# A change to a kernel

A Trainium2 kernel in raw Bass. Each change is traced through the code before it is run; then its result is given, and at the end why.

## The inputs

From the reference program:

~~~python
D_MODEL = 1024
BATCH = 1
SEQ = 256
DEPTH = 2
DEC_BATCH = 1
DEC_SEQ = 512
PAST_LEN = 128
GRID_W = 64
N_MIXERS = 2
EXPAND = 2
BRANCH_WIDTH = EXPAND * D_MODEL
SSD_HEAD_DIM = 64
SSD_HEADS = BRANCH_WIDTH // SSD_HEAD_DIM
SSD_GROUPS = 4
SSD_STATE = 128
SSD_CONV = 5
SSD_CHUNK = 128
SSD_CONV_DIM = BRANCH_WIDTH + 2 * SSD_GROUPS * SSD_STATE
NA_HEAD_DIM = 64
NA_HEADS = BRANCH_WIDTH // NA_HEAD_DIM
NA_KH = 8
NA_KW = 16
MEM_TOKENS = 256
MEM_HEADS = 4
MEM_HEAD_DIM = D_MODEL // MEM_HEADS
MEM_WIDTH = MEM_HEADS * MEM_HEAD_DIM
MIX_WIDTH = BRANCH_WIDTH + MEM_WIDTH
SSD_IN = MIX_WIDTH + SSD_CONV_DIM + 2 * SSD_HEADS + MEM_WIDTH
NA_IN = MIX_WIDTH + 3 * BRANCH_WIDTH + MEM_WIDTH
N_SSD_LAYERS = (DEPTH + 1) // 2
N_NA_LAYERS = DEPTH // 2
EPS = 1e-6
kernel_name = 'hybrid_ssd_natten_memory_encoder'
_drawn_inputs = setup_inputs
def setup_inputs(seed: int = 0) -> dict:
    key = jax.random.key(seed)
    ks = jax.random.split(key, 20)
    f32 = jnp.float32
    def nrm(k, shape, scale):
        return jax.random.normal(k, shape, f32) * scale
    def dt_bias(k):
        dt = jnp.exp(jax.random.uniform(k, (N_SSD_LAYERS, SSD_HEADS), f32,
                                        np.log(1e-3), np.log(1e-1)))
        return dt + jnp.log(-jnp.expm1(-dt))
    def a_log(k):
        return jnp.log(jax.random.uniform(k, (N_SSD_LAYERS, SSD_HEADS), f32, 1.0, 16.0))
    return {
        'x_prompt': nrm(ks[0], (BATCH, SEQ, D_MODEL), 1.0),
        'x_sample': nrm(ks[1], (DEC_BATCH, DEC_SEQ, D_MODEL), 1.0),
        'mem_prompt': nrm(ks[2], (BATCH, MEM_TOKENS, D_MODEL), 1.0),
        'mem_sample': nrm(ks[3], (DEC_BATCH, MEM_TOKENS, D_MODEL), 1.0),
        'pre_g': 1.0 + nrm(ks[4], (DEPTH, D_MODEL), 0.02),
        'post_g': 1.0 + nrm(ks[5], (DEPTH, D_MODEL), 0.02),
        'mem_g': 1.0 + nrm(ks[6], (DEPTH, D_MODEL), 0.02),
        'w_mem_kv': nrm(ks[7], (DEPTH, D_MODEL, 2 * MEM_WIDTH), D_MODEL ** -0.5),
        'w_out': nrm(ks[8], (DEPTH, MIX_WIDTH, D_MODEL), MIX_WIDTH ** -0.5),
        'ssd_w_in': nrm(ks[9], (N_SSD_LAYERS, D_MODEL, SSD_IN), D_MODEL ** -0.5),
        'ssd_conv_w': nrm(ks[10], (N_SSD_LAYERS, SSD_CONV, SSD_CONV_DIM), SSD_CONV ** -0.5),
        'ssd_conv_b': nrm(ks[11], (N_SSD_LAYERS, SSD_CONV_DIM), 0.02),
        'ssd_dt_bias_f': dt_bias(ks[12]),
        'ssd_dt_bias_b': dt_bias(ks[13]),
        'ssd_a_log_f': a_log(ks[14]),
        'ssd_a_log_b': a_log(ks[15]),
        'ssd_d': 1.0 + nrm(ks[16], (N_SSD_LAYERS, SSD_HEADS), 0.02),
        'ssd_norm_g': 1.0 + nrm(ks[17], (N_SSD_LAYERS, BRANCH_WIDTH), 0.02),
        'na_w_in': nrm(ks[18], (N_NA_LAYERS, D_MODEL, NA_IN), D_MODEL ** -0.5),
        'na_rpb': nrm(ks[19], (N_NA_LAYERS, NA_HEADS, 2 * NA_KH - 1, 2 * NA_KW - 1), 0.1),
    }
def setup_inputs(seed=0):
    import zlib
    import numpy as np
    out = dict(_drawn_inputs(seed))
    spreads = {}
    factors = {'mem_g': 8.0, 'ssd_d': 14.027, 'ssd_norm_g': 8.413, 'na_rpb': 22.668}
    for name, (base, spread) in spreads.items():
        noise = np.random.default_rng([zlib.crc32(name.encode()), seed]).standard_normal(out[name].shape)
        drawn = base * np.exp(spread * noise) if base else spread * noise
        out[name] = jnp.asarray(drawn.astype(out[name].dtype))
    for name, factor in factors.items():
        out[name] = (out[name] * factor).astype(out[name].dtype)
    return out
~~~

## The kernel

This version passes the check below. Parts that the changes do not touch are left out, as marked.

~~~python
from contextlib import ExitStack
import concourse.bass as bass
from concourse import mybir
P = 128
D = 1024
KC = D // P
NP_, NS = 256, 512
T = NP_ + NS
NT = T // P
MIX = 3072
INNER = 2048
CONV = 3072
# ... lines 13 to 23 left out
class Count:
    def __init__(self, start=0):
        self.base, self.k, self.start, self.per = 0, start, start, None
    def enter(self, i, per):
        self.at, self.per, self.base = self.k, per, i * per
# ... lines 29 to 36 left out
class Chain:
    def __init__(self, eng, sem, start=0):
        self.eng, self.sem, self.n = eng, sem, Count(start)
    def add(self, ins):
        ins.then_inc(self.sem, 1)
        self.n.next()
        return self.n.value
    def wait(self, value=None):
        self.eng.wait_ge(self.sem, self.n.value if value is None else value)
# ... lines 46 to 48 left out
def encoder_kernel(nc, x_prompt, x_sample, mem_prompt, mem_sample, pre_g, post_g, mem_g, w_mem_kv, w_out,
# ... lines 50 to 52 left out
    with ctx:
        ctx.enter_context(nc.allow_non_contiguous_dma(reason="small constants"))
        def sb(name, shape, dt=F32):
            return ctx.enter_context(nc.sbuf_tensor(name, shape, dt))
        def sem(name):
            return ctx.enter_context(nc.semaphore(name))
# ... lines 59 to 62 left out
        acc = sb("acc", [P, NT, D])
        ident, mask_u, mask_l, ones = (sb(n, [P, P]) for n in ("ident", "mask_u", "mask_l", "ones"))
        eps = sb("eps", [P, 1])
        rssd = sb("rssd", [P, NT])
        NR, TAIL = 25032, 1352
        phases = iter(range(9))
        bank = [ctx.enter_context(nc.psum_tensor(f"bank{i}", [P, 512], F32)) for i in range(8)]
        DB, A = bank[0:2], bank[2:8]
        class Region:
            def __init__(self, phase, size=NR):
                self.at, self.size = 0, size
                self.R = phase.enter_context(nc.sbuf_tensor(f"R{next(phases)}", [P, size], F32))
# ... lines 75 to 94 left out
        raw_landed = [sem("raw_landed0"), sem("raw_landed1")]
        w_ready, unit_done = sem("w_ready"), sem("unit_done")
        half_done, dense_free = sem("half_done"), sem("dense_free")
        out_done, out_added = sem("out_done"), sem("out_added")
        mix_ready = sem("mix_ready")
        passed, constants = sem("passed"), sem("constants")
        dve_c, act_c, pool_c = sem("dve_c"), sem("act_c"), sem("pool_c")
# ... lines 102 to 110 left out
        def load_unit(sp, src, dims):
            s = U["sp"].k % 2
            dst = Wraw[:, s, :].rearrange("p (k c) -> p k c", k=dims)
            sp.wait_ge(w_ready, U["sp"].value + 1)
            settle(sp)
            sp.dma_start(dst, src).then_inc(raw_landed[s], 16)
            U["sp"].next()
        def load_f(sp, w, col):
            load_unit(sp, w.rearrange("(k p) c -> p k c", p=P)[:, :, col], KC)
# ... lines 120 to 123 left out
        def split_unit(pool):
# ... lines 125 to 129 left out
            pool.tensor_scalar(Wh[:, s, :], Wraw[:, s, :], 1.0, 1.0, ALU.mult, ALU.mult).then_inc(pool_c, 1)
# ... lines 131 to 160 left out
        def act_take(act, fns, units=1, between=None):
            u, h, hd = U["act"], HF["act"], HD["act"]
            for n, fn in enumerate(fns):
# ... lines 164 to 172 left out
                fn(DB[h.k % 2]).then_inc(dense_free, 1)
                h.next()
        def take_spans(act, dst, func=ACT.Copy, scale=1.0):
# ... lines 176 to 178 left out
        def pe_out_tiles(pe, tiles, mix=MIXED):
# ... lines 180 to 206 left out
        def dve_out_tiles(dve, half, tiles, then=None, first=False):
            u, o, od = U["dve"], OF["dve"], OD["dve"]
            for i in tiles:
                dst = acc[:, i, half * 512:(half + 1) * 512]
# ... lines 211 to 216 left out
                if first:
                    dve.tensor_copy(dst, A[4 + o.k % 2][:, :]).then_inc(out_added, 1)
                else:
                    dve.tensor_tensor(dst, A[4 + o.k % 2][:, :], dst, ALU.add).then_inc(out_added, 1)
# ... lines 221 to 241 left out
        def setup():
            def sync(sp):
                pass
            def gpsimd(pool):
# ... lines 246 to 250 left out
                c.add(pool.memset(ones[:, :], 1.0))
                c.link(pool.memset(eps[:, :], EPS))
                c.add(pool.affine_select(out=ident[:, :], in_=ident[:, :], compare_op=ALU.not_equal, fill=1.0,
# ... lines 254 to 263 left out
                act.sem_inc(dense_free, 2)
                act.wait_ge(constants, 1)
            def vector(dve):
                dve.sem_inc(out_added, 2)
# ... lines 268 to 275 stand in the diff
                    sem(f"{name}_{x}") for x in ("sums", "roots", "normed", "turned", "hi", "lo"))
            def act_root(self, act, cols):
                act.activation(self.sd[:, cols], self.ss[:, cols], ACT.Sqrt, scale=1.0 / D, bias=eps[:, 0:1])\
                    .then_inc(self.roots, 1)
            def act_sums(self, act, junk, ready=None, then=None, each=False):
                n = len(self.tiles)
                for i, x in enumerate(self.tiles):
                    if ready is not None:
# ... lines 284 to 287 left out
                    if each:
                        act.wait_ge(self.sums, i + 1)
                        self.act_root(act, slice(i, i + 1))
                    if then is not None:
                        then(i)
                if not each:
                    act.wait_ge(self.sums, n)
                    self.act_root(act, slice(0, n))
            def act_turned(self, act, i):
                for half in range(2):
                    act.wait_ge(self.turned, 2 * i + half + 1)
                    k = slice(4 * half, 4 * half + 4)
                    act.activation(self.where(self.H[0], k, i), self.src(i, half), ACT.Copy).then_inc(self.hi, 1)
            def src(self, i, half):
                b = self.banks[(2 * i + half) % len(self.banks)][:, :]
                if self.where.rows is None or self.where.rows(i) is None:
# ... lines 304 to 308 left out
            def dve_roots(self, dve, c):
                n = len(self.tiles)
                dve.wait_ge(self.roots, 1)
                c.link(dve.reciprocal(self.r[:, 0:n], self.sd[:, 0:n]))
# ... lines 313 to 320 stand in the diff
                    dve.wait_ge(self.hi, 2 * i + half + 1)
                    dve.tensor_tensor(self.where(self.H[1], k, i), self.src(i, half),
                                      self.where(self.H[0], k, i).bitcast(F32), ALU.subtract).then_inc(self.lo, 1)
            def pe(self, pe, i):
                pe.wait_ge(self.normed, i + 1)
                n = len(self.banks)
                for half in range(2):
                    if 2 * i + half >= n:
                        pe.wait_ge(self.lo, 2 * i + half - n + 1)
                    for k in range(4):
                        kk = 4 * half + k
                        mm = pe.transpose(self.banks[(2 * i + half) % n][:, k * P:(k + 1) * P],
                                          self.xn[i % 2][:, kk * P:(kk + 1) * P], ident[:, :])
                    mm.then_inc(self.turned, 1)
            def pe_end(self, pe):
                pe.wait_ge(self.lo, 2 * len(self.tiles))
        class Part:
            def __init__(self, sync, gpsimd, scalar, vector, tensor):
                self.sync, self.gpsimd, self.scalar, self.vector, self.tensor = sync, gpsimd, scalar, vector, tensor
        def run_block(*parts):
            with nc.Block() as block:
                @block.sync
                def _(sp):
# ... lines 344 to 346 left out
                def _(pool):
# ... lines 348 to 350 left out
                def _(act):
# ... lines 352 to 354 left out
                def _(dve):
# ... lines 356 to 358 left out
                def _(pe):
# ... lines 360 to 372 left out
        def tensor_at(name, at, shape, dt):
            with ExitStack() as own:
                if at:
                    own.enter_context(nc.sbuf_tensor(name + "_at", [P, at], F32))
                return own.enter_context(nc.sbuf_tensor(name, shape, dt))
        class Next:
            def begins(self, part):
                self.mem_norm, self.load_mem, self.load_mem_gain, self.mem_sums, self.mem_roots = (
                    part.mem_norm, part.load_mem, part.load_mem_gain, part.mem_sums, part.mem_roots)
        class Places:
            def __init__(self, phase):
                self.mix = tensor_at("M_last", 0, [P, 3, T], F32R)
                self.r = Region(phase, NR - 2 * KC * 512)
            def __call__(self, at, *dims):
                self.r.at = at
                return self.r(*dims)
        class ValueBlock:
            def __init__(self, place):
                self.tiles = [place(3840 + 512 * i, 512) for i in range(8)] + [place(9200 + 512 * i, 512) for i in range(2)]
# ... lines 392 to 398 stand in the diff
                              .rearrange("(k p) c -> p k c", p=P), 2)
# ... lines 400 to 406 stand in the diff
                for _ in range(4):
                    U["act"].next()
                for t in range(NT):
                    if t < NT - 1:
# ... lines 411 to 413 left out
                    act.activation(self.tiles[t], self.banks[t][:, :], ACT.Copy).then_inc(self.taken, 1)
# ... lines 415 to 437 left out
        def memory_phase(phase, L, pre=None, place=None, ssd=None):
            w_in = (ssd_w_in if L == 0 else na_w_in)[0]
            q_col, z_col = (S_Q if L == 0 else N_QM), INNER
            wkv = w_mem_kv[L]
            if L == 0:
# ... lines 443 to 445 left out
                small = [r(10) for _ in range(3)]
                nmax, psum_, pinv = r(NT), r(NT), r(NT)
                pre.window(r)
                xn = xx = [r(D), r(D)]
                gain = r(D)
                mem_all = r(4, D)
                mem = [mem_all[:, i, :] for i in range(4)]
            else:
# ... lines 454 to 456 left out
                small = [place(8192 + 10 * i, 10) for i in range(3)]
                nmax, psum_, pinv = (place(8222 + NT * i, NT) for i in range(3))
                mem = [place(o, D) for o in (8240, 9264, 10288, 12864)]
                gain, post_gain = place(2048, D), place(0, D)
                xn, xx = [place(15488, D), place(3072, D)], [place(15488, D), place(11328, D)]
                macc, res = mem[0:2], mem[2:4]
                post = [place(15424 + NT * i, NT) for i in range(3)]
            with ExitStack() as kv_only:
                Mem_h, Mem_l = (kv_only.enter_context(nc.sbuf_tensor(f"Mem_{x}{L}", [P, KC, 512], F32R)) for x in "hl")
            with ExitStack() as heads:
                qm, zm, pT, gated = (heads.enter_context(nc.sbuf_tensor(f"{x}{L}", [P, 2, T], F32))[:, :, :]
                                     for x in ("qm", "zm", "pT", "gated"))
                prob = heads.enter_context(nc.sbuf_tensor(f"prob{L}", [P, NT, 256], F32))
            if L:
                with ExitStack() as after:
                    place.heads = Region(after, 2 * KC * 512 - T)
# ... lines 473 to 479 stand in the diff
                sem(n + x) for x in ("v_done", "v_taken", "scored", "max_ready", "prob_ready", "prob_normed"))
            p_turned, pT_ready, mixed, gate_ready, hi_ready = (
                sem(n + x) for x in ("p_turned", "pT_ready", "mixed", "gate_ready", "hi_ready"))
            stored = sem(n + "stored")
            post_gain_landed, summed, added, post_sums, post_root, post_scaled, x1_stored = (
                sem(n + x) if L else None for x in ("post_gain_landed", "summed", "added", "post_sums", "post_root",
                                                    "post_scaled", "x1_stored"))
            macc_landed, res_landed = ([sem(f"{n}{x}{i}") for i in range(2)] if L else None
                                       for x in ("macc_landed", "res_landed"))
            where = InOrder() if L == 0 else ByColumn()
            def timed(x, q, out):
                if L == 0:
                    return x
                pat = "(r c) -> {} c r" if out else "(c r) -> {} c r"
# ... lines 494 to 504 stand in the diff
            for h in range(4):
                order += [f"z{h}"] * 2
                if h < 3:
                    order += ([] if pre is None else [f"pre{h}"]) + [f"q{h + 1}"]
# ... lines 509 to 512 left out
            order += (["v_block"] * 4 if pre is None else ["pre3"]) + ["out3"] * 2
# ... lines 514 to 516 left out
            V_BANK = [A[4], A[5], DB[k_halves % 2], DB[(k_halves + 1) % 2]]
# ... lines 518 to 521 left out
                return unit0 + order.index(f"out{h}")
            def out_unit(h):
                return out_at(h) + 2 + 2
            if pre is not None:
                pre.scheduled(unit0 + len(order), half0 + halves(order), evicted, scored, mixed, stored)
# ... lines 527 to 534 stand in the diff
                    sp.dma_start(macc[i % 2], macc_dram[i * P:(i + 1) * P, :]).then_inc(macc_landed[i % 2], 16)
                def load_res(i):
                    if i >= 2:
# ... lines 538 to 558 stand in the diff
                        sp.dma_start(post_gain, post_g[0:1, :].broadcast_to([P, D])).then_inc(post_gain_landed, 16)
                    if L == 1 and 3 <= u <= 4:
                        load_macc(2 * u - 4)
                        load_macc(2 * u - 3)
                    if L == 1 and 7 <= u <= 10:
# ... lines 564 to 572 stand in the diff
                                  .rearrange("(k p) c -> p k c", p=P), 2)
                if L == 1:
                    for i in range(NT):
                        sp.wait_ge(added, i + 1)
                    sp.dma_start(x1_dram.rearrange("(i p) c -> p i c", p=P), acc[:, :, :]).then_inc(x1_stored, 16)
                def load_head(h, base):
                    for s in range(2):
                        load_f(sp, w_in, slice(base + h * 256 + s * P, base + h * 256 + (s + 1) * P))
                load_head(0, q_col)
                for h in range(4):
                    load_head(h, z_col)
                    if pre is not None and h == 0:
                        sp.wait_ge(x_norm.turned, 2 * NT)
                        pre.sync(sp, None)
                    if pre is not None and h < 3:
# ... lines 588 to 600 left out
                if L == 0:
# ... lines 602 to 604 left out
                    sp.dma_start(macc_dram.rearrange("(i p) c -> p i c", p=P), acc[:, :, :])\
                        .then_inc(stored, 16)
# ... lines 607 to 610 left out
            def scalar(act):
                if L == 0:
                    act.activation(pinv[:, 0:1], eps[:, 0:1], ACT.Sqrt)
                    def landed(i):
                        if i < 3:
                            act.wait_ge((mem_landed[0], second_landed, mem_landed[1])[i], 16)
# ... lines 617 to 623 left out
                def take_group(u, g):
# ... lines 625 to 631 left out
                    act.activation(kT[:, u, 256 * g:256 * g + 256], DB[h.k % 2][:, 0:256], ACT.Copy)\
                        .then_inc(dense_free, 1)
                    h.next()
                def take_v(half):
                    for _ in range(4):
                        U["act"].next()
                    for i, t in enumerate(V_ORDER[half]):
                        if i < 3:
                            act.wait_ge(v_done, 3 * half + i + 1)
                        else:
                            act.wait_ge(unit_done, U["act"].value + 2)
                        act.activation(v_at[t][half], V_BANK[t][:, :], ACT.Copy)\
                            .then_inc(v_taken, 1)
# ... lines 645 to 652 stand in the diff
                        take_k(u)
                        x_norm.act_turned(act, u - 2)
                    for half in range(2):
                        take_v(half)
                else:
                    ss, sd, _ = post
                    for i in range(NT):
# ... lines 660 to 662 left out
                        act.activation(xx[1], acc[:, i, :], ACT.Square, accum_out=ss[:, i:i + 1]).then_inc(post_sums, 1)
# ... lines 664 to 666 left out
                    act.activation(sd, ss, ACT.Sqrt, scale=1.0 / D, bias=eps[:, 0:1]).then_inc(post_root, 1)
# ... lines 668 to 681 left out
                for h in range(4):
                    if h:
# ... lines 684 to 686 left out
                        act.activation(Mh[:, :, :], gated, ACT.Copy).then_inc(hi_ready, 1)
# ... lines 688 to 709 left out
                    act.activation(pT[:, :, 0:NP_], A[3][:, :].rearrange("p (m t) -> p m t", m=2), ACT.Copy)\
                        .then_inc(pT_ready, 1)
                    for m in range(2):
                        act.wait_ge(p_turned, h * 3 + 2 + m)
                        act.activation(pT[:, m, NP_:T], A[4 + m][:, :], ACT.Copy).then_inc(pT_ready, 1)
                    if h < 3:
                        take_q(h + 1, 1)
                def last_high():
                    act.wait_ge(gate_ready, 12)
                    act.wait_ge(unit_done, out_unit(2))
                    act.activation(Mh[:, :, :], gated, ACT.Copy).then_inc(hi_ready, 1)
                if pre is not None:
# ... lines 722 to 725 left out
                    place.v.scalar(act, 0)
                for _ in range(2):
                    U["act"].next()
            def vector(dve):
                c = chain(dve, "dve")
# ... lines 731 to 737 stand in the diff
                        if i % 2:
# ... lines 739 to 745 stand in the diff
                        if i:
                            x_norm.dve_low(dve, i - 1)
                    x_norm.dve_low(dve, NT - 1)
                else:
                    for i in range(NT):
                        dve.wait_ge(macc_landed[i % 2], 16 * (i // 2 + 1))
                        dve.scalar_tensor_tensor(acc[:, i, :], acc[:, i, :], rssd[:, i:i + 1], macc[i % 2],
                                                 ALU.mult, ALU.add).then_inc(summed, 1)
# ... lines 754 to 756 left out
                    for i in range(NT):
                        dve.scalar_tensor_tensor(acc[:, i, :], acc[:, i, :], post[2][:, i:i + 1], post_gain,
                                                 ALU.mult, ALU.mult).then_inc(post_scaled, 1)
                        dve.wait_ge(res_landed[i % 2], 16 * (i // 2 + 1))
                        dve.wait_ge(post_scaled, i + 1)
                        dve.tensor_tensor(acc[:, i, :], acc[:, i, :], res[i % 2], ALU.add).then_inc(added, 1)
                    x_norm.dve_roots(dve, c)
                    dve.wait_ge(gain_landed, 32)
# ... lines 765 to 769 left out
                dve.wait_ge(x_norm.normed, NT)
                if L == 1:
                    dve.wait_ge(x1_stored, 16)
                for h in range(4):
# ... lines 774 to 794 left out
                    dve.tensor_tensor(timed(gated[:, :, 0:NP_], 0, True),
                                      timed(A[0][:, :].rearrange("p (f t) -> p f t", f=2), 0, False),
                                      timed(zm[:, :, 0:NP_], 0, False), ALU.mult).then_inc(gate_ready, 1)
                    for f in range(2):
                        dve.wait_ge(mixed, h * 3 + 2 + f)
                        dve.tensor_tensor(timed(gated[:, f, NP_:T], 1, True), timed(A[1 + f][:, :], 1, False),
                                          timed(zm[:, f, NP_:T], 1, False), ALU.mult).then_inc(gate_ready, 1)
# ... lines 802 to 804 left out
                    if pre is not None:
                        pre.vector(dve, h, "low")
                U["dve"].k = out_at(3)
                for half in range(2):
# ... lines 809 to 815 stand in the diff
                else:
                    mem_norm.pe_end(pe)
                def keys_by_group():
                    w, h = U["pe"], HF["pe"]
                    for g in range(2):
                        if g:
                            mem_norm.pe_end(pe)
                        for u in range(2):
# ... lines 824 to 828 left out
                            for k in range(KC):
                                for i, (y, x) in enumerate(((wh, Mem_h), (wh, Mem_l), (wl, Mem_h))):
                                    mm = pe.matmul(DB[h.k % 2][:, 0:256], y[:, k, :], x[:, k, 256 * g:256 * g + 256],
                                                   start=(k == 0 and i == 0), stop=(k == KC - 1 and i == 2))
                            h.next()
                            if g:
                                mm.then_inc(unit_done, 1)
# ... lines 836 to 842 stand in the diff
                    if order[u] == "k":
                        pe_dense(pe, [(0, 512)], H=(Mem_h, Mem_l))
                    elif u == 0:
                        keys_by_group()
                    if L == 0 and 1 <= u <= NT:
                        x_norm.pe(pe, u - 1)
                pe.wait_ge(out_added, OF["pe"].value + 2)
                for u in range(8):
# ... lines 851 to 855 left out
                    for i, t in enumerate(V_ORDER[half]):
                        tok = slice(t * P, (t + 1) * P)
# ... lines 858 to 876 left out
                for h in range(4):
# ... lines 878 to 912 left out
                    pe.wait_ge(pT_ready, h * 3 + 3)
# ... lines 914 to 935 left out
            def load_mem(sp, i):
                src = (mem_prompt if i < 2 else mem_sample)[0, i % 2 * P:(i % 2 + 1) * P, :]
                sp.dma_start(mem[i], src).then_inc(mem_landed[i // 2], 16)
            def load_mem_gain(sp):
                sp.dma_start(gain, mem_g[1:2, :].broadcast_to([P, D])).then_inc(gain_landed, 16)
            def mem_sums(act):
                mem_norm.act_sums(act, place(0, D), lambda i: act.wait_ge(mem_landed[i // 2], 32) if i % 2 == 0 else None)
            def mem_roots(dve, c):
                dve.wait_ge(gain_landed, 16)
# ... lines 945 to 948 left out
        class Prelude:
            def __init__(self):
                self.cst = [sem(f"g_const{i}") for i in range(3)]
                (self.cw_turned, self.dt_steps, self.dt_dve, self.dt_pe, self.acs_stored, self.ab_landed,
                 self.conv_done, self.silu_done, self.zeroed, self.pads_set, self.padded) = (
                    sem("g_" + x) for x in ("cw_turned", "dt_steps", "dt_dve", "dt_pe", "acs_stored", "ab_landed",
                                            "conv_done", "silu_done", "zeroed", "pads_set", "padded"))
            def window(self, r):
# ... lines 957 to 972 left out
                with ExitStack() as tail:
                    tail.enter_context(nc.sbuf_tensor("heads_room", [P, 2 * KC * 512], F32))
# ... lines 975 to 989 left out
            def load_ab(self, sp, n):
                sp.dma_start(self.ab.rearrange("p d h t -> p d (h t)"),
                             acs_dram.rearrange("(d h) t -> d (h t)", d=2)[:, n * 2 * T:(n + 1) * 2 * T]
                             .unsqueeze(0).broadcast_to([P, 2, 2 * T])).then_inc(self.ab_landed, 16)
            def sync(self, sp, h):
                load_x, load_b, load_c = self.loads(sp)
                if h is None:
# ... lines 997 to 1005 left out
                    for h in range(2):
                        sp.dma_start(self.dcol[64 * h:64 * h + 64, :], ssd_d[0].rearrange("(n h) -> h n", h=2)[h:h + 1, :]
                                     .broadcast_to([64, PAIRS])).then_inc(cst[2], 16)
# ... lines 1009 to 1049 left out
            def scalar(self, act, h, at):
# ... lines 1051 to 1053 left out
                if (h, at) == (0, "z"):
                    act.wait_ge(self.cw_turned, 1)
                    act.activation(self.cw, A[0][:, 0:160], ACT.Copy).then_inc(dt_steps, 1)
# ... lines 1057 to 1075 left out
                elif (h, at) == (2, "z"):
# ... lines 1077 to 1079 left out
                    act.activation(self.acsf[x64, 0:512], A[4][x64, :], ACT.Copy).then_inc(dt_steps, 1)
                    act.activation(self.acsf[x64, 512:T], A[5][x64, 0:256], ACT.Copy).then_inc(dt_steps, 1)
# ... lines 1082 to 1168 left out
            def tensor(self, pe, h):
                stage, a_tok = self.stage, self.a_tok
                if h == 0:
                    pe.wait_ge(self.cst[0], 48)
                    pe.transpose(A[0][:, 0:120], stage[0:120, 0, :], ident[0:120, 0:120])
                    pe.transpose(A[0][:, 120:160], stage[0:40, 1, :], ident[0:40, 0:40]).then_inc(self.cw_turned, 1)
# ... lines 1175 to 1203 left out
        def ssd_phase(phase, pre, nxt, mixes):
# ... lines 1205 to 1218 left out
            ab_landed, conv_done, silu_done, padded, stored = (
                pre.ab_landed, pre.conv_done, pre.silu_done, pre.padded, pre.stored)
            (bt_turned, bc_done, cb_taken, bt_taken, x_turned, x_scaled, states_done, prev_set, carried, seg_ready, seg_exp,
             ab_exp, dec_ready, cs_ready, y_done, gated, hi_ready, sq_done, sq_summed, summed, reduced, rooted,
             expanded) = (
                sem("g_" + x) for x in (
# ... lines 1225 to 1304 left out
            def scalar(act):
# ... lines 1306 to 1315 left out
                for n in range(PAIRS):
# ... lines 1317 to 1347 left out
                    act.activation(prev[:, 1, 3, :], A[3][:, 3 * P:4 * P], ACT.Copy).then_inc(prev_set, 1)
# ... lines 1349 to 1377 left out
                    act.activation(mix(n)[0], y, ACT.Copy, scale=cw[:, n + 144:n + 145]).then_inc(hi_ready, 1)
# ... lines 1379 to 1388 left out
            def vector(dve):
# ... lines 1390 to 1408 left out
                for n in range(PAIRS):
# ... lines 1410 to 1463 left out
                    dve.tensor_tensor(seg, seg, both_heads(cb_l), ALU.mult).then_inc(dec_ready, 1)
# ... lines 1465 to 1490 left out
                    elif out_in(n):
                        U["dve"].k = out_unit(n)
                        dve.wait_ge(dense_free, evicted(dense))
                        if n == 2:
                            dve.wait_ge(stored, 16)
# ... lines 1496 to 1510 left out
                    dve.tensor_tensor(y, y, z, ALU.mult).then_inc(gated, 1)
# ... lines 1512 to 1537 left out
            def tensor(pe):
# ... lines 1539 to 1621 left out
                for half in range(2):
                    for k in range(2):
# ... lines 1624 to 1626 left out
                        nxt.mem_norm.pe(pe, 2 * half + k)
                    pe_out_tiles(pe, (4, 5), last_mix)
            nxt.counts = unit0 + unit_index(PAIRS) + 2, half0 + 2 * dense_index(PAIRS), mix0 + 8
            nxt.stored, nxt.expanded = stored, expanded
            return Part(sync, gpsimd, scalar, vector, tensor)
        def attention_phase(phase, place, begun):
# ... lines 1633 to 1637 left out
            B = [(0, 0, 256, NP_ + 128, NP_ + 64, 0, 3), (0, 256, 256, NP_ + 256, NP_ + 192, 0, 4),
                 (1, 0, 192, NP_, NP_, 256, 2), (1, 192, 192, NP_ + 384, NP_ + 320, 448, 5),
                 (2, 0, 160, 0, 0, 640, 0), (2, 160, 160, 128, 96, 800, 1)]
            S_AT = [0, 256, 512, 704, 896, 1056]
            IN_ORDER = (4, 5, 2, 3, 0, 1)
# ... lines 1643 to 1649 stand in the diff
            ss, sd, rr = (place(8112 + NT * i, NT) for i in range(3))
            PT, Sb, Bm = heads(2, 12, P), heads(2, NSC), heads(2, NM)
            res_a, res_b, res_c = place(4992, 3, D), place(9200, 2, D), place(12096, 1, D)
            res = [res_a[:, i, :] for i in range(3)] + [res_b[:, i, :] for i in range(2)] + [res_c[:, 0, :]]
            gain, junk = place(13120, D), place(14144, D)
            (bm_ready, scored, max_ready, prob_ready, prob_normed, p_turned, pT_ready, pv_done, gated, hi_ready) = (
                sem("n_" + x) for x in (
                    "bm_ready", "scored", "max_ready", "prob_ready", "prob_normed", "p_turned", "pT_ready",
                    "pv_done", "gated", "hi_ready"))
            gain_landed, prompt_gated = sem("n_gain_landed"), sem("n_prompt_gated")
            bias_landed = [sem("n_bias_landed0"), sem("n_bias_landed1")]
            res_landed, squared, rooted, inverted, normed, done, stored, gain_up, done_last = (
                sem("n_" + x) for x in ("res_landed", "squared", "rooted", "inverted", "normed", "done", "stored",
                                        "gain_up", "done_last"))
            GAIN = A[2:4]
            def p_banks(n, h):
                return [A[3], DB[0], DB[1]] if n == LAST and h else A[3 * h:3 * h + 3]
# ... lines 1667 to 1678 left out
            def load_res(sp, part):
                r, i, n = ((res_a, 0, 3), (res_b, 3, 2), (res_c, 5, 1))[part]
                sp.dma_start(r, x1_dram[i * P:(i + n) * P, :].rearrange("(i p) c -> p i c", p=P)).then_inc(res_landed, 16)
            def sync(sp):
                def step(n, a, prev):
# ... lines 1684 to 1707 left out
                    if n == 1:
                        sp.wait_ge(begun.mixed, 12)
                        sp.wait_ge(begun.x1_stored, 16)
                        sp.dma_start(gain, post_g[1:2, :].broadcast_to([P, D])).then_inc(gain_landed, 16)
# ... lines 1712 to 1714 left out
                def end():
# ... lines 1716 to 1719 left out
                    for i in range(NT):
# ... lines 1721 to 1724 left out
                        dst = y_prompt[0, i * P:(i + 1) * P, :] if i < 2 else y_sample[0, (i - 2) * P:(i - 1) * P, :]
                        sp.dma_start(dst, acc[:, i, :]).then_inc(stored, 16)
                    sp.wait_ge(stored, 16 * NT)
                steps(step, end)
            def gpsimd(pool):
# ... lines 1730 to 1768 left out
                def end():
# ... lines 1770 to 1772 left out
                    for i in range(NT - 1):
                        pool.wait_ge(normed, i + 1)
                        pool.tensor_tensor(acc[:, i, :], acc[:, i, :], res[i], ALU.add).then_inc(done, 1)
                steps(step, end)
            def scalar(act):
                def probs(n, h):
                    act.wait_ge(max_ready, n * 2 + (h + 1))
                    for b, (_, _, w, _, _, _, o) in enumerate(B):
                        s = Sb[:, h, S_AT[b]:S_AT[b] + w]
                        i = act.activation(s, s, ACT.Exp, bias=nmax[:, o, h:h + 1],
                                           accum_out=sums[:, o, h:h + 1])
                    i.then_inc(prob_ready, 1)
                def take_pt(n):
                    for h in range(2):
                        act.wait_ge(p_turned, n * 2 + (h + 1))
# ... lines 1788 to 1798 stand in the diff
                def out_units():
                    U["act"].next()
                    U["act"].next()
                def step(n, a, prev):
# ... lines 1803 to 1807 left out
                    if n == LAST:
                        act_take(act, [lambda b: act.activation(kF[:, 0:NP_], b[:, 0:NP_], ACT.Copy),
                                       lambda b: act.activation(kF[:, NP_:T], b[:, 0:NS], ACT.Copy)],
# ... lines 1811 to 1835 left out
                def end():
                    take_pt(LAST)
                    act.wait_ge(pT_ready, 2 * PAIRS)
                    act.wait_ge(gain_landed, 16)
                    for half in range(2):
                        i = act.activation(GAIN[half][:, :], gain[:, half * 512:(half + 1) * 512], ACT.Copy)
                    i.then_inc(gain_up, 1)
                    high(LAST, 1)
                    out_units()
                    for i in range(NT):
# ... lines 1846 to 1848 left out
                        act.activation(junk, acc[:, i, :], ACT.Square, accum_out=ss[:, i:i + 1]).then_inc(squared, 1)
# ... lines 1850 to 1853 left out
            def vector(dve):
# ... lines 1855 to 1872 left out
                def low(n, a):
# ... lines 1874 to 1880 left out
                def scores(n):
                    dve.wait_ge(bm_ready, n + 1)
                    for h in range(2):
                        dve.wait_ge(scored, n * 2 + (h + 1))
                        for b in IN_ORDER:
                            bk, c0, w, _, _, m, o = B[b]
# ... lines 1887 to 1909 left out
                def end():
# ... lines 1911 to 1920 left out
                    dve.wait_ge(gain_up, 1)
                    for _ in range(2):
                        U["dve"].next()
                    def finish(i):
# ... lines 1925 to 1930 left out
                        m.then_inc(normed, 1)
                    for at, (i, half) in enumerate(LAST_TILES):
                        dst = acc[:, i, half * 512:(half + 1) * 512]
                        dve.wait_ge(out_done, OD["dve"].value + at + 1)
                        dve.tensor_tensor(dst, A[4 + at % 2][:, :], dst, ALU.add).then_inc(out_added, 1)
# ... lines 1936 to 1938 left out
                    dve.wait_ge(normed, NT)
                    dve.wait_ge(res_landed, 48)
                    dve.tensor_tensor(acc[:, NT - 1, :], acc[:, NT - 1, :], res[NT - 1], ALU.add).then_inc(done_last, 1)
                steps(step, end)
            def tensor(pe):
                def score(n):
# ... lines 1945 to 1948 left out
                    for b in IN_ORDER:
                        bk, c0, w, q0, k0, _, _ = B[b]
# ... lines 1951 to 1956 left out
                        for h in range(2):
                            f = slice(64 * h, 64 * h + 64)
                            mm = pe.matmul(A[3 * h + bk][:, c0:c0 + w], qF[f, q0:q0 + P], kF[f, k0:k0 + w],
                                           start=True, stop=True)
                            if b == IN_ORDER[-1]:
                                mm.then_inc(scored, 1)
                def turn_p(n):
                    for h in range(2):
# ... lines 1965 to 1972 stand in the diff
                def apply_v(n):
                    pe.wait_ge(pT_ready, n * 2 + 2)
                    pe.wait_ge(values.shifted, 128 * (n // 4 + 1))
                    for b, blk in enumerate(B):
                        o = blk[6]
                        bk, c0 = (0, (o - 2) * P) if o >= 2 else (1, o * P)
                        js = [j for j in range(12) if PTS[j][0] == b]
                        for j in js:
                            t = PTS[j][3]
                            for h in range(2):
                                f = slice(64 * h, 64 * h + 64)
                                at = n % 4 * P + 64 * h
                                mm = pe.matmul(A[bk][f, c0:c0 + P], values.tiles[values.of_unit[t]][:, at:at + 64],
                                               PT[:, h, j, :],
# ... lines 1987 to 2039 left out
        with ExitStack() as phase:
            pre = Prelude()
            memory0 = memory_phase(phase, 0, pre)
            ssd = ssd_phase(phase, pre, nxt, mixes)
# ... lines 2044 to 2069 left out
~~~

## The check

Each version is built for the chip and then run in the instruction-level simulator with its race detector on. The run must end, and the outputs must be finite and agree with the reference within bounds. A version can fail by a data race, a semaphore race, a deadlock, NaN or inf, wrong values, a read of memory that it has not written, or a refusal by the build. The simulator fills memory that was never written with NaN and refuses most reads of bytes that still belong to an earlier tile.

## Change 1, to the kernel above

~~~diff
--- before.py
+++ after.py
@@ -268,8 +268,8 @@
                 dve.wait_ge(constants, 1)
             return Part(sync, gpsimd, scalar, vector, tensor)
         class Norm:
-            def __init__(self, name, tiles, gain, where, xn, small, H=None, banks=A[0:4]):
-                self.banks = banks
+            def __init__(self, name, tiles, gain, where, xn, small, H=None, banks=A[0:4], gain_banks=None):
+                self.banks, self.gain_banks = banks, gain_banks
                 self.tiles, self.gain, self.where, self.xn, self.H = tiles, gain, where, xn, H or (Hh, Hl)
                 self.ss, self.sd, self.r = small
                 self.sums, self.roots, self.normed, self.turned, self.hi, self.lo = (
@@ -313,8 +313,15 @@
             def dve_normed(self, dve, i):
                 if i >= 2:
                     dve.wait_ge(self.turned, 2 * (i - 1))
-                dve.scalar_tensor_tensor(self.xn[i % 2], self.tiles[i], self.r[:, i:i + 1], self.gain,
-                                         ALU.mult, ALU.mult).then_inc(self.normed, 1)
+                if self.gain_banks is None:
+                    dve.scalar_tensor_tensor(self.xn[i % 2], self.tiles[i], self.r[:, i:i + 1], self.gain,
+                                             ALU.mult, ALU.mult).then_inc(self.normed, 1)
+                    return
+                for half, bank in enumerate(self.gain_banks):
+                    cols = slice(half * 512, half * 512 + 512)
+                    n = dve.scalar_tensor_tensor(self.xn[i % 2][:, cols], self.tiles[i][:, cols], self.r[:, i:i + 1],
+                                                 bank[:, :], ALU.mult, ALU.mult)
+                n.then_inc(self.normed, 1)
             def dve_low(self, dve, i):
                 for half in range(2):
                     k = slice(4 * half, 4 * half + 4)
@@ -392,7 +399,7 @@
                 self.tokens = [0, P] + [NP_ + P * i for i in range(4)]
                 self.banks = [A[3], A[4], A[5], A[2], DB[0], DB[1]]
                 self.done, self.taken, self.shifted = (sem("n_v_" + x) for x in ("done", "taken", "shifted"))
-                self.of_unit = [2, 6, 3, 7, 8, 5, 0, 9, 1]
+                self.of_unit = [2, 6, 3, 7, 8, 5, 0, 9, 1, 4]
             def load(self, sp, g):
                 for j in range(4):
                     load_unit(sp, na_w_in[0, j * 256:(j + 1) * 256, N_V + g * 512:N_V + (g + 1) * 512]
@@ -400,7 +407,7 @@
             def shift(self, sp, g):
                 v = self.tiles
                 sp.wait_ge(self.taken, 6 * (g + 1))
-                for dst, low, high, at in ((6, 2, 3, 64), (7, 3, 4, 64), (8, 4, 5, 64), (9, 0, 1, 96)):
+                for dst, low, high, at in ((6, 2, 3, 64), (7, 3, 4, 64), (8, 4, 5, 64), (9, 0, 1, 64)):
                     sp.dma_start(v[dst][0:P - at, :], v[low][at:P, :]).then_inc(self.shifted, 16)
                     sp.dma_start(v[dst][P - at:P, :], v[high][0:at, :]).then_inc(self.shifted, 16)
             def scalar(self, act, g):
@@ -473,7 +480,7 @@
                     place.mix_low = after.enter_context(nc.sbuf_tensor("M_last_low", [P, T], F32R))
             n = f"m{L}_"
             mem_landed = [sem(f"{n}mem_landed{i}") for i in range(2)]
-            second_landed = None if L else sem(n + "second_landed")
+            second_landed, gain_up = (None if L else sem(n + x) for x in ("second_landed", "gain_up"))
             x_landed = [sem(f"{n}x_landed{i}") for i in range(2)]
             gain_landed = sem(n + "gain_landed")
             v_done, v_taken, scored, max_ready, prob_ready, prob_normed = (
@@ -494,11 +501,12 @@
                 lead = "p f" if len(x.shape) == 3 else "p"
                 return x.rearrange(f"{lead} {pat.format(lead)}", r=(4, 8)[q])
             mem_norm = Norm(n + "nm", mem, gain, InOrder(), xn, small, H=(Mem_h, Mem_l),
-                            banks=A[1:4] if L else A[0:4])
+                            banks=A[1:4] if L else A[0:4], gain_banks=None if L else A[4:6])
             x_norm = Norm(n + "nx", [acc[:, i, :] for i in range(NT)], gain, where, xx,
-                          [s[:, 4:10] for s in small])
+                          [s[:, 4:10] for s in small], gain_banks=None if L else A[4:6])
             group = [0, 0, 1, 1, 1, 1]
             unit0, half0, mix0 = (0, 0, 0) if L == 0 else ssd.counts
+            WARM = 20
             order = ["k"] * 8 + ["v"] * 8 + ["q0"] * 2
             if L == 0:
                 order[0:2] = ["k_by_group"] * 2
@@ -527,8 +535,17 @@
             def sync(sp):
                 if L == 0:
                     sp.dma_start(mem[0], mem_prompt[0, 0:P, :]).then_inc(mem_landed[0], 16)
-                    sp.dma_start(gain, mem_g[0:1, :].broadcast_to([P, D])).then_inc(gain_landed, 16)
+                    load_f(sp, wkv, slice(0, P))
+                    sp.dma_start(gain[0:1, :], mem_g[0:1, :]).then_inc(gain_landed, 16)
                     sp.dma_start(mem[1], mem_prompt[0, P:2 * P, :]).then_inc(second_landed, 16)
+                    sp.dma_start(mem_all[:, 2:4, :], mem_sample[0].rearrange("(i p) c -> p i c", p=P))\
+                        .then_inc(mem_landed[1], 16)
+                    load_f(sp, wkv, slice(P, 2 * P))
+                    sp.dma_start(gain[32:33, :], pre_g[0:1, :]).then_inc(gain_landed, 16)
+                    sp.dma_start(acc[:, 0:2, :], x_prompt[0].rearrange("(i p) c -> p i c", p=P))\
+                        .then_inc(x_landed[0], 16)
+                    sp.dma_start(acc[:, 2:6, :], x_sample[0].rearrange("(i p) c -> p i c", p=P))\
+                        .then_inc(x_landed[1], 16)
                 def load_macc(i):
                     if i >= 2:
                         sp.wait_ge(summed, i - 1)
@@ -538,21 +555,15 @@
                         sp.wait_ge(added, i - 1)
                     src = x_prompt[0, i * P:(i + 1) * P, :] if i < 2 else x_sample[0, (i - 2) * P:(i - 1) * P, :]
                     sp.dma_start(res[i % 2], src).then_inc(res_landed[i % 2], 16)
-                for u in range(16):
-                    if L == 0 and u == 2:
-                        sp.dma_start(acc[:, 0:2, :], x_prompt[0].rearrange("(i p) c -> p i c", p=P))\
-                            .then_inc(x_landed[0], 16)
-                        sp.dma_start(acc[:, 2:6, :], x_sample[0].rearrange("(i p) c -> p i c", p=P))\
-                            .then_inc(x_landed[1], 16)
-                    if u == 2:
+                for u in range(0 if L else 2, 16):
+                    if L == 1 and u == 2:
                         sp.wait_ge(mem_norm.normed, 4)
                         sp.dma_start(gain, pre_g[L:L + 1, :].broadcast_to([P, D])).then_inc(gain_landed, 16)
-                        if L == 1:
-                            sp.wait_ge(ssd.stored, 16)
-                            for i in range(2):
-                                load_macc(i)
-                            for i in range(2):
-                                load_res(i)
+                        sp.wait_ge(ssd.stored, 16)
+                        for i in range(2):
+                            load_macc(i)
+                        for i in range(2):
+                            load_res(i)
                     if L == 1 and u == 3:
                         OF["sp"].k += 8 * 2 * NT
                         sp.wait_ge(out_added, OF["sp"].value + 2)
@@ -564,9 +575,6 @@
                         load_res(u - 5)
                     if u < 8:
                         load_f(sp, wkv, slice(u * P, (u + 1) * P))
-                        if L == 0 and u == 0:
-                            sp.dma_start(mem_all[:, 2:4, :], mem_sample[0].rearrange("(i p) c -> p i c", p=P))\
-                                .then_inc(mem_landed[1], 16)
                     else:
                         half, j = (u - 8) // 4, u % 4
                         load_unit(sp, wkv[j * 256:(j + 1) * 256, D + half * 512:D + (half + 1) * 512]
@@ -645,8 +653,8 @@
                 if L == 0:
                     take_group(0, 0)
                     mem_norm.act_turned(act, 2)
+                    mem_norm.act_turned(act, 3)
                     take_group(1, 0)
-                    mem_norm.act_turned(act, 3)
                     x_norm.act_sums(act, mem[0], lambda i: act.wait_ge(x_landed[i // 2], 16) if i in (0, 2) else None,
                                     lambda i: take_group(i // 2, 1) if i in (1, 3) else None, each=True)
                     for u in range(2, 8):
@@ -731,7 +739,7 @@
                 if pre is not None:
                     pre.vector(dve, c, None)
                 if L == 0:
-                    dve.wait_ge(gain_landed, 16)
+                    dve.wait_ge(gain_up, 1)
                     for i in range(4):
                         mem_norm.dve_root(dve, c, i)
                         mem_norm.dve_normed(dve, i)
@@ -739,7 +747,7 @@
                             mem_norm.dve_low(dve, i - 1)
                             mem_norm.dve_low(dve, i)
                 if L == 0:
-                    dve.wait_ge(gain_landed, 32)
+                    dve.wait_ge(gain_up, 2)
                     for i in range(NT):
                         x_norm.dve_root(dve, c, i)
                         x_norm.dve_normed(dve, i)
@@ -809,7 +817,16 @@
                     dve_out(dve, (half,), None if pre is None else lambda k: pre.tap(2 * half + k))
                 U["dve"].k, HF["dve"].k = unit0 + len(order), half0 + halves(order)
             def tensor(pe):
+                def broadcast_gain(row):
+                    pe.wait_ge(gain_landed, 16 * (row // 32 + 1))
+                    for half in range(2):
+                        mm = pe.matmul(A[4 + half][:, :], ones[row:row + 1, :],
+                                       gain[row:row + 1, half * 512:half * 512 + 512], start=True, stop=True)
+                    mm.then_inc(gain_up, 1)
                 if L == 0:
+                    broadcast_gain(0)
+                    for _ in range(WARM):
+                        pe.transpose(DB[0][:, 0:P], ident[:, :], ident[:, :])
                     for i in range(2):
                         mem_norm.pe(pe, i)
                     pe.wait_ge(mem_norm.lo, 4)
@@ -836,7 +853,10 @@
                             else:
                                 mm.then_inc(half_done, 1)
                                 HD["pe"].next()
-                                mem_norm.pe(pe, 2 + u)
+                            if g == u == 0:
+                                mem_norm.pe(pe, 2)
+                                mem_norm.pe(pe, 3)
+                                broadcast_gain(32)
                     w.next()
                     w.next()
                 for u in range(8):
@@ -1643,7 +1663,9 @@
             NSC, NM = 1216, 960
             PTS = [(0, 0, 128, 1), (0, 128, 128, 3), (1, 0, 128, 3), (1, 128, 128, 4),
                    (2, 0, 128, 0), (3, 64, 128, 5), (4, 0, 128, 6), (5, 32, 128, 8),
-                   (2, 128, 64, 2), (3, 0, 64, 4), (4, 128, 32, 8), (5, 0, 32, 7)]
+                   (2, 128, 64, 2), (3, 0, 64, 9), (4, 128, 32, 8), (5, 0, 32, 7)]
+            TURNS = [(S_AT[b] + k0, w) for b, k0, w, _ in PTS[:8]] + [(S_AT[2] + 128, 128), (S_AT[4] + 128, 64)]
+            SHORT = [(8, 0, 64, 0), (9, 64, 128, 0), (10, 0, 32, P), (11, 32, 64, P)]
             mask = place(8240, NM)
             gs, gq = place(15488, 2, 2, 256), place(11328, 2, 2, 192)
             nmx, nmax, sums, rinv = (place(8064 + 2 * NT * i, NT, 2) for i in range(4))
@@ -1788,11 +1810,9 @@
                         bk = p_banks(n, h)
                         act.activation(PT[:, h, 0:4, :], bk[0][:, :].rearrange("p (j q) -> p j q", q=P), ACT.Copy)
                         act.activation(PT[:, h, 4:8, :], bk[1][:, :].rearrange("p (j q) -> p j q", q=P), ACT.Copy)
-                        act.activation(PT[0:64, h, 8:10, :],
-                                       bk[2][0:64, 0:256].rearrange("p (j q) -> p j q", q=P), ACT.Copy)
-                        act.activation(PT[0:32, h, 10:12, :],
-                                       bk[2][0:32, 256:512].rearrange("p (j q) -> p j q", q=P), ACT.Copy)\
-                            .then_inc(pT_ready, 1)
+                        for j, r0, r1, c0 in SHORT:
+                            i = act.activation(PT[r0:r1, h, j, :], bk[2][r0:r1, c0:c0 + P], ACT.Copy)
+                        i.then_inc(pT_ready, 1)
                 def high(n, a):
                     act.wait_ge(gated, n + 1)
                     act.activation(last_hi[a] if n >= LAST - 1 else Mh[:, a, :], y, ACT.Copy).then_inc(hi_ready, 1)
@@ -1965,8 +1985,7 @@
                         pe.wait_ge(prob_normed, n * 2 + (h + 1))
                         if h and n < LAST:
                             pe.wait_ge(out_added, OF["pe"].value + 2)
-                        for j, (b, k0, w, _) in enumerate(PTS):
-                            at = S_AT[b] + k0
+                        for j, (at, w) in enumerate(TURNS):
                             mm = pe.transpose(p_banks(n, h)[j // 4][0:w, (j % 4) * P:(j % 4 + 1) * P],
                                               Sb[:, h, at:at + w], ident[:, :])
                         mm.then_inc(p_turned, 1)
~~~

### Trace

1. Hunks in order.
- Norm gets `gain_banks`. `dve_normed` can run as two 512-column halves with a PSUM gain operand, incrementing `normed` once.
- ValueBlock: `of_unit` gains a tenth entry, 4. Tile 9 shifts at 64 instead of 96.
- `gain_up` semaphore (L=0). Both L=0 norms get `gain_banks=A[4:6]`. `WARM = 20`.
- SP, L=0: units 0 and 1, one-row gains into `gain[0:1]` and `gain[32:33]`, and mem and x loads all move to the front. The loop starts at 2.
- ACT: `act_turned(act, 3)` moves before `take_group(1, 0)`.
- DVE waits on `gain_up` 1 and 2.
- PE: `broadcast_gain`, warm transposes into DB[0], and both `mem_norm.pe(2)` and `(3)` after the first key group.
- Attention: PTS entry 9 uses unit 9; TURNS has 10 transposes; SHORT has four copies.

2. Loop bounds. `range(0 if L else 2, 16)` parses as start 0 for L=1 and 2 for L=0. Units 0 and 1 are loaded once in each layer: by the explicit `load_f` calls in L=0, by the loop in L=1. The L=1 body at `u == 2` keeps its wait on `normed` 4 and its broadcast load. This closes.

3. Two-half `dve_normed`. in0 is SBUF, the scalar is SBUF, and in1 is `bank[:, :]`, [128,512] in PSUM. The Trainium skill's PSUM page allows a VectorE instruction one tensor input from PSUM; this has exactly one. Columns 0:512 and 512:1024 cover xn. `n.then_inc(self.normed, 1)` sits on the second half, and VectorE is a strict FIFO, so the count stays one per tile. Legal.

4. `broadcast_gain`. Stationary `ones[row:row+1, :]` is K=1, M=128. Moving `gain[row:row+1, ...]` is 512 fp32 columns, one bank. Both operands start at partition 0 or 32, a legal row tile. The output is 1.0 times the gain on all 128 partitions, with `start=True`. `gain_up` becomes 1, then 2, matching the DVE waits. Rows 0 and 32 are the only gain bytes read through the banks.

5. Could the second broadcast overwrite A[4:6] while VectorE still reads the first gain? It comes after `mem_norm.pe(pe, 3)`, whose `pe.wait_ge(self.normed, i + 1)` asks for 4, so all four mem tiles are normed. V later reuses A[4], A[5] after `x_norm.pe(5)`, which waits for `normed` 6. Both norms' transposes in L=0 use A[0:4], so no bank is shared. Closed.

6. Deadlock around the reordering.
- PE group g=0, u=0 increments `half_done`, then transposes mem tiles 2 and 3.
- Its `lo` waits reach at most 4, already met by `pe.wait_ge(mem_norm.lo, 4)`.
- DVE normed(2) needs `turned` 2 and normed(3) needs 4, both supplied by tiles 0 and 1.
- ACT takes group (0,0), then turns 2 and 3, which feed DVE's lows; then it takes (1,0), which PE computes next.
- g=1 waits through `pe_end` for `lo` 8.

No cycle appears. The warm transposes write DB[0] on PE alone, before the keys overwrite it with `start`.

7. Attention turns. S_AT[2]+128 = 640, width 128, covers 640..767: block 2 columns 128..191, then block 3 columns 0..63, as S_AT[3] = 704. S_AT[4]+128 = 1024, width 64, covers block 4 columns 128..159, then block 5 columns 0..31 (S_AT[5] = 1056). SHORT copies rows 0:64 to j=8, 64:128 to j=9, 0:32 to j=10 and 32:64 to j=11, all at legal quadrant starts.

8. Do the values match these rows?
- j=9: block 3 starts at key 576, so rows 64..127 need keys 576..639. Unit 9 is tile 4, tokens 512..639, whose rows 64..127 are those.
- j=11: block 5 starts at key 96, so rows 32..63 need 96..127. Tile 9 now starts at token 64, so they match.
- j=8: keys 384..447 at rows 0..63 of tile 3 match.
- j=10: keys 128..159 at rows 0..31 of tile 1 match.

The two tile 9 DMAs copy 64 rows each. `apply_v` multiplies all 128 partitions, so PT rows outside SHORT must be zero. The clearing of PT is in left-out lines; nothing printed shows it partial.

9. Now `gain_landed` in L=0. Before, the second gain DMA followed `sp.wait_ge(mem_norm.normed, 4)`, which DVE could reach only past `dve.wait_ge(gain_landed, 16)`. That wait no longer applies to L=0. Now SP issues row 0 with `.then_inc(gain_landed, 16)`, two more DMAs, `load_f(sp, wkv, slice(P, 2 * P))`, then row 32 with `.then_inc(gain_landed, 16)`.

10. Does anything order the second gain after the first has landed? The printed wait between is `sp.wait_ge(w_ready, U["sp"].value + 1)` for unit 1, followed by `settle`, whose body is left out. `w_ready` concerns Wraw, and even a split of unit 0 would only follow `raw_landed[0]`. Neither name involves the gain transfer. So both gain DMAs can be in flight together.

11. What does PE's first wait, `pe.wait_ge(gain_landed, 16 * (row // 32 + 1))` = 16, then mean? The Trainium skill's DMA page says a DMA's 16 comes as separate increments from engines that finish independently, that completion is not FIFO per issuing engine, and that two in-flight DMAs on one semaphore can satisfy a threshold before the first has landed. For example, 8 increments from each DMA give 16 while part of row 0 is missing. Sharing the SP queue does not order them. The wait at 32 is sound, since it needs all. Elsewhere this kernel gives concurrent early loads separate semaphores: `mem_landed[0]` beside `second_landed`.

12. Forecast. Addresses, banks, row layouts and operand legality hold on the printed lines. The surviving fault is the wait for 16 on `gain_landed`, which increments of two unordered DMAs can meet, at the very start of the first phase. The same weakness exposes row 0 to an early read, but the ambiguous wait comes first. A semaphore race is the expected report. The remaining doubts are the left-out `settle` and PT clearing.

Verdict before the run: it fails with a semaphore race (chance of passing: 20 in 100).

### Result

The version failed with a semaphore race.

~~~text
SemaphoreRace: PE (I-7227) waits for semaphore $134 m0_gain_landed >= 16, which can be met by SP (I-56) (incremented it to 16) and also by SP (I-62) (incremented it to 32): on hardware the wait may pass after either.
~~~

## Trying a fix

Steps 9 to 11 found this fault: PE's wait (I-7227) for `m0_gain_landed` >= 16 can draw on both SP gain loads, I-56 to `gain[0:1]` and I-62 to `gain[32:33]`. A wait on SP before the second load orders them without spending another semaphore.

~~~diff
--- before.py
+++ after.py
@@ -542,4 +542,5 @@
                         .then_inc(mem_landed[1], 16)
                     load_f(sp, wkv, slice(P, 2 * P))
+                    sp.wait_ge(gain_landed, 16)
                     sp.dma_start(gain[32:33, :], pre_g[0:1, :]).then_inc(gain_landed, 16)
                     sp.dma_start(acc[:, 0:2, :], x_prompt[0].rearrange("(i p) c -> p i c", p=P))\
~~~

The second load's increments now follow all sixteen counted ones of the first, so the wait for 16 means row 0 alone and the wait for 32 means both rows. The first load waits on no engine, so SP cannot deadlock there. What remains is a fault hidden behind this early report: PT rows 0 to 63 of entry 9, and the other rows outside `SHORT`, rest on a left-out clearing. Chance of passing: 82 in 100.

The patched version passed the check.

The run confirms the cure in the simulator; the patched version was not run on a chip. The wait adds more order than needed: the row 32 load and both x loads behind it no longer overlap the row 0 load. A semaphore of its own for row 32 would avoid that. The forecast's "The first load waits on no engine" is false: `load_f(sp, wkv, slice(0, P))` before it contains `sp.wait_ge(w_ready, U["sp"].value + 1)`. The conclusion about the added wait stands, because SP has issued the row 0 load before it reaches that wait, and an issued DMA waits on no semaphore. The `PT` clearing was named as left out.

## Why change 1 failed

The Trainium skill's DMA page gives the rule: each engine of a DMA adds its own increment, completion is not FIFO per issuing engine, and only the full count means that the data has landed. Before the change, `sp.wait_ge(mem_norm.normed, 4)` kept the second gain load behind DVE's own wait for 16. By that page a chip could be harmed too: PE could multiply a `gain` row that has not fully landed (not run).

The trace in hindsight. The forecast before the first run was right, and step 11 decided it, on steps 9 and 10. Recounted: the `lo` waits of the moved transposes reach 4, `pe_end` asks for 8, the joint turns cover 640..767 and 1024..1087, and tile 9 rows 32..63 hold tokens 96..127. Step 10 rested partly on the unseen body of `settle`; the message settles that it does not order the loads. The doubt in step 8 about clearing `PT` is settled for the simulator by the patched version, which keeps the attention hunks unchanged.

To carry over. When a change moves a DMA ahead of a wait that stood between two loads on one semaphore, check every wait below the total count: unless something still orders the second load after the first has landed, or after the wait itself, both can feed it.
